# A change to a kernel

A Trainium2 kernel in raw Bass. Each change is traced through the code before it is run; then its result is given, and at the end why.

## The inputs

From the reference program:

~~~python
D_MODEL = 2048
BATCH = 1
SEQ = 256
DEPTH = 1
CHUNK = 64
N_META = 16
HEAD_DIM = 128
SB_HEADS = 8
FOX_HEADS = 8
SB_WIDTH = SB_HEADS * HEAD_DIM
FOX_WIDTH = FOX_HEADS * HEAD_DIM
MIX_WIDTH = SB_WIDTH + FOX_WIDTH
C_IN = 3 * SB_WIDTH + 4 * FOX_WIDTH + FOX_HEADS
Q_BLOCK = 128
PEER_HEADS = 8
PEER_TOPK = 16
N_KEYS = 128
N_EXPERTS = N_KEYS * N_KEYS
D_KEY = 256
PEER_BLOCK = 128
EPS = 1e-6
N_ATTN_HEADS = 8
ATTN_WIDTH = N_ATTN_HEADS * HEAD_DIM
MOBA_BLOCK = 256
MOBA_TOPK = 3
Q_CHUNK = 32
ROPE_THETA = 10000.0
SSM_WIDTH = D_MODEL // 2
SSM_GROUP = 16
SSM_GROUPS = SSM_WIDTH // SSM_GROUP
SSM_STATE = 64
FFN_HIDDEN = 5632
CONV_WIDTH = 3
N_BRANCHES = 2
N_MOD = 6
IN_WIDTH = 3 * ATTN_WIDTH + SSM_WIDTH + N_BRANCHES * D_MODEL
NEG_INF = -1e30
_drawn_inputs = setup_inputs
def setup_inputs(seed=0):
    out = dict(first_inputs(seed))
    for name, value in second_inputs(seed + 1).items():
        if name != "x":
            out[name + "_2"] = value
    return out
def setup_inputs(seed=0):
    import zlib
    import numpy as np
    out = dict(_drawn_inputs(seed))
    spreads = {}
    factors = {'fox_q_gain': 4.75,
     'fox_k_gain': 5.353,
     'sb_out_gain': 2.991,
     'fox_out_gain': 4.491,
     'norm_ffn': 2.714,
     'b_mod_2': 7.94,
     'norm1_g_2': 8.0,
     'q_norm_g_2': 8.0,
     'k_norm_g_2': 8.0,
     'ssm_lambda_re_2': 64.0,
     'ssm_lambda_im_2': 64.0,
     'ssm_log_dt_2': 64.0,
     'ssm_b_re_2': 64.0,
     'ssm_b_im_2': 64.0,
     'ssm_c_re_2': 64.0,
     'ssm_c_im_2': 64.0,
     'w_glu_2': 3.336,
     'b_glu_2': 196.793,
     'norm2_g_2': 8.0,
     'conv_b_2': 33.473}
    for name, (base, spread) in spreads.items():
        noise = np.random.default_rng([zlib.crc32(name.encode()), seed]).standard_normal(out[name].shape)
        drawn = base * np.exp(spread * noise) if base else spread * noise
        out[name] = __import__('jax').numpy.asarray(drawn.astype(out[name].dtype))
    for name, factor in factors.items():
        out[name] = (out[name] * factor).astype(out[name].dtype)
    return out
~~~

## The kernel

This version passes the check below. Parts that the changes do not touch are left out, as marked.

~~~python
from contextlib import ExitStack, contextmanager
import numpy as np
import concourse.bass as bass
from concourse import mybir
F32 = mybir.dt.float32
F32R = mybir.dt.float32r
I32 = mybir.dt.int32
U32 = mybir.dt.uint32
ALU = mybir.AluOpType
ACT = mybir.ActivationFunctionType
AX = mybir.AxisListType
P = 128
SEQ = 256
META = 16
KEYS = META + SEQ
D = 2048
KC = D // P
HEADS = 8
RING = 4
HALF = 1024
PAIRS = 2
SCALE = float(P) ** -0.5
EPS = 1e-6
TOPK = 16
GATED = 68
BESIDE = 128 - GATED
N_SUB = 128
SLOTS = HEADS * TOPK
FFN = 5632
FC = FFN // P
N_MOD = 6
MOD_FIRST = 3
MOD_RING = 4
QK_ROUNDS = (0, 8, 2, 10, 4, 12, 6, 14)
SCAN, HEADS_AT = 5, 45
FOX_AT, SB_AT = 21, 26
MOD_EARLY = 2
NEG = -1e30
LOWEST = -3.0e38
ROUND = 12582912.0
INV_2PI = 0.15915494309189535
TWO_PI_PARTS = (6.28125, 2029 / 2.0**20, 2 * np.pi - 6.28125 - 2029 / 2.0**20)
PI_BELOW = 3.1415925
STREAM = [("w_in", 112), ("w_out", 32), ("w_query", 32), ("peer_u", 256), ("peer_v", 256), ("w_in_2", 128),
          ("w_glu", 8), ("w_attn_br", 16), ("w_ssm_br", 16), ("w_out_2", 32), ("w_up", 176), ("w_down", 88)]
FIRST = {}
_n = 0
for _name, _halves in STREAM:
    FIRST[_name] = _n
    _n += _halves
TOTAL = _n
SPLITS = {"h": 4, "merged": 8, "h2": 12, "h3": 16, "ys0": 17, "ya": 18, "ys": 20, "m2": 24, "h4": 28}
class Steps:
    def __init__(self, eng, sem):
        self.eng, self.sem, self.done, self.turn = eng, sem, 0, 0
    def link(self, ins):
        ins.then_inc(self.sem, 1)
        self.done += 1
        self.eng.wait_ge(self.sem, self.turn + self.done)
    @contextmanager
    def loop(self, turns, links):
        with self.eng.Fori(0, turns) as i:
            before, self.turn = self.done, i * links
            yield i
            assert self.done - before == links, (self.done - before, links)
            self.turn = 0
            self.done = before + links * turns
def quarter(q):
    return slice(q * HALF // 2, (q + 1) * HALF // 2)
def build(nc, d, out):
    ctx = ExitStack()
    with ctx:
        def sb(name, shape, dt=F32):
            return ctx.enter_context(nc.sbuf_tensor(name, shape, dt))
        def sem(name):
            return ctx.enter_context(nc.semaphore(name))
        at = -(-nc.sbuf_base // 32) * 32
        arena = sb("arena", [P, 2 * KC * KEYS])
        hhi = nc.alloc_sbuf_tensor_at("hhi", [P, KC, KEYS], F32R, offset=at)
        hlo = nc.alloc_sbuf_tensor_at("hlo", [P, KC, KEYS], F32R, offset=at + KC * KEYS * 4)
        raw = sb("raw", [P, RING, HALF])
        whi = sb("whi", [P, PAIRS, HALF], F32R)
        wlo = sb("wlo", [P, PAIRS, HALF], F32R)
        at_big = -(-nc.sbuf_base // 32) * 32
# ... lines 85 to 93 left out
        causal = sb("causal", [P, 2, KEYS])
        vecs = sb("vecs", [P, 240])
        mod = sb("mod", [P, N_MOD * KC])
        gmod = sb("gmod", [P, KC])
        rstd = sb("rstd", [P, 2, KEYS])
        small = sb("small", [P, 44])
        late = sb("late", [P, 768])
        picked = late[:, :].rearrange("p (a b) -> p a b", a=3)
        convw = late[:, 0:352].rearrange("p (a b) -> p a b", a=4)
        posi = late[:, 352:608].bitcast(I32)
        lamp = late[:, 608:768].rearrange("p (a b) -> p a b", a=5)
        small_t = sb("small_t", [P, 10, 16])
        small2 = sb("small2", [P, 2, 32])
        idx = sb("idx", [P, 3, 16], U32)
        PS = ctx.enter_context(nc.psum_tensor("PS", [P, 8, 512], F32))
        def region(start, *shape):
            n = 1
            for s in shape:
                n *= s
            assert start + n <= 128 * SEQ
            v = big[:, start:start + n]
            if len(shape) == 1:
                return v
            names = "abcd"[:len(shape)]
            return v.rearrange(f"p ({' '.join(names)}) -> p {' '.join(names)}",
                               **{k: s for k, s in zip(names, shape)})
        V_MIX, V_SBG, V_FOXG, V_QG, V_KG, V_FFN = 0, 16, 24, 32, 33, 34
        V_N1, V_QG2, V_KG2, V_D, V_BGLU, V_N2, V_BMOD, V_C, V_FREQ, V_BF = 50, 66, 67, 68, 76, 84, 100, 196, 212, 213
# ... lines 122 to 126 left out
        x2 = region(128 * SEQ - KC * SEQ, KC, SEQ)
# ... lines 128 to 147 left out
        TAIL = 88
# ... lines 149 to 179 left out
        a2_p = [region(B2 + 1536 + 2560 * k, 2, 2, SEQ) for k in range(2)]
        a2_pt = [region(B2 + 2560 + 2560 * k, 2, 2, SEQ) for k in range(2)]
        ysh = nc.alloc_sbuf_tensor_at("ysh", [P, 8, SEQ], F32R, offset=at_big + 4 * (B2 + 6144))
        ysl = nc.alloc_sbuf_tensor_at("ysl", [P, 8, SEQ], F32R, offset=at_big + 4 * (B2 + 8192))
        glug = region(B2, 8, SEQ)
        mhi = nc.alloc_sbuf_tensor_at("mhi", [P, 8, SEQ], F32R, offset=at_big + 4 * 8 * SEQ)
        mlo = nc.alloc_sbuf_tensor_at("mlo", [P, 8, SEQ], F32R, offset=at_big + 4 * 16 * SEQ)
        mtmp = region(B2 + 2048, 2, SEQ)
        h2b = region(B2 + 2560, KC, SEQ)
        sqb = region(B2 + 6656, KC, SEQ)
        acc_t = region(0, 2, D)
        act = region(0, FC, SEQ)
        cva = region(B2, SEQ)
        cgt = region(B2 + 256, SEQ)
        keysx = region((TAIL - 8) * SEQ, D)
        raw_in = [sem(f"raw_in{s}") for s in range(RING)]
        hi_ready = sem("hi_ready")
        lo_ready = sem("lo_ready")
        quarters_used = sem("quarters_used")
        in_f32, in_hi, in_ready = sem("in_f32"), sem("in_hi"), sem("in_ready")
        stage_hi, stage_lo = sem("stage_hi"), sem("stage_lo")
        x1_saved, x1_back, x0_again = sem("x1_saved"), sem("x1_back"), sem("x0_again")
        banks_free = sem("banks_free")
        vecs_in = sem("vecs_in")
        x_in = [sem(f"x_in{g}") for g in range(4)]
# ... lines 205 to 210 left out
        squares_mid, squares_pv, squares_end = (sem("squares_" + n) for n in "mid pv end".split())
        sums = sem("sums")
        added_mid, added_end = sem("added_mid"), sem("added_end")
        var_ready = sem("var_ready")
        rstd_ready = sem("rstd_ready")
# ... lines 216 to 249 left out
        ang_ready, sin_ready, rot_sq, swapped, rot_done = (sem("r_" + n) for n in "ang sin sq swapped done".split())
        lam_in, lam_a, lam_b, lam_c, lam_d = (sem("l_" + n) for n in "in a b c d".split())
        bc_in = [sem(f"s5_bcin{s}") for s in range(2)]
        c_in = sem("s5_cin")
        bc_used, s5_lam, s5_raw, s5_u, s5_bu, s5_angr, s5_sinr, s5_x, s5_y, s5_ys, s5_gel = (
            sem("s5_" + n) for n in "bcused lam raw u bu ang sin x y ys gelu".split())
        glu_ready = sem("glu_ready")
        gated = sem("gated")
        m_done = sem("m_done")
        x3_ready = sem("x3_ready")
        up_pre, up_silu, act_ready = (sem("up_" + n) for n in "pre silu ready".split())
        acc_copied_a, acc_copied_v, acc_turned = sem("acc_copied_a"), sem("acc_copied_v"), sem("acc_turned")
        y_ready = sem("y_ready")
        y_out = sem("y_out")
        block = ctx.enter_context(nc.Block())
        @block.sync
        def _(sp):
            for g in range(4):
                sp.dma_start(x0[:, 4 * g:4 * g + 4, :], d["x"][:, 4 * g:4 * g + 4, :]).then_inc(x_in[g], 16)
            sp.dma_start(vecs[:, :], d["vecs"]).then_inc(vecs_in, 16)
            sp.dma_start(wf[:, :, :], d["w_f"]).then_inc(vecs_in, 16)
            for name, halves in STREAM:
                with sp.Fori(0, halves // RING) as g:
                    for s in range(RING):
                        sp.wait_ge(lo_ready, g * (2 * RING) + 2 * (FIRST[name] + s + 1))
                        sp.dma_start(raw[:, s, :], d[name][g * RING + s]).then_inc(raw_in[s], 16)
            for q in range(4):
                sp.wait_ge(y_ready, q + 1)
                sp.dma_start(out[:, 4 * q:4 * q + 4, :], x2[:, 4 * q:4 * q + 4, :]).then_inc(y_out, 16)
            sp.wait_ge(y_out, 64)
        @block.gpsimd
        def _(pool):
# ... lines 282 to 306 left out
            def add_square(h, total, one, squared, added):
                if 1 <= h < HEADS - 1:
                    pool.wait_ge(squared, h + 1)
                    pool.wait_ge(added, h - 1)
                    pool.tensor_tensor(total, total, one, ALU.add).then_inc(added, 1)
            for h in range(HEADS + 2):
                add_square(h, fox_sum, fox_sq, fa_squared, fa_added)
                add_square(h - 2, sb_sum, sb_sq, sb_squared, sb_added)
            pool.wait_ge(in_ready, SPLITS["h"] + 4)
            def add_tiles(of, squared, added):
                for n in range(1, KC - 1):
                    pool.wait_ge(squared, n + 1)
                    pool.wait_ge(added, n - 1)
                    pool.tensor_tensor(of[:, 0, :], of[:, 0, :], of[:, n, :], ALU.add).then_inc(added, 1)
# ... lines 321 to 330 left out
            pool.wait_ge(stage_lo, 48)
            with pool.Fori(MOD_FIRST, N_MOD) as part:
                for kc in range(KC):
                    pool.wait_ge(modw_used, part * KC + kc + 1)
                    pool.dma_start(modring_late[:, kc % MOD_RING, :],
                                   d["w_mod"][part * KC + kc]).then_inc(modw_in[kc % MOD_RING], 16)
            pool.wait_ge(stage_lo, N_SUB)
            pool.dma_start(cst[:, :, :, :], d["s5_c"]).then_inc(c_in, 16)
            for n in range(8):
                if n >= 2:
                    pool.wait_ge(bc_used, n - 1)
                pool.dma_start(bst[:, n % 2, :, :], d["s5_b"][n]).then_inc(bc_in[n % 2], 16)
            add_tiles(sqb, squares_end, added_end)
        @block.tensor
        def _(pe):
            def three(out, hi, lo, rhi, rlo, start, stop, **more):
                pe.matmul(out, hi, rhi, start=start, stop=False, **more)
                pe.matmul(out, hi, rlo, start=False, stop=False, **more)
                return pe.matmul(out, lo, rhi, start=False, stop=stop, **more)
            def dense(name, chunk0, width, turns=None, inputs=None):
                first, n = turns or (0, dict(STREAM)[name] // 8)
                if inputs is not None:
                    dense_turn(name, chunk0, width, first, inputs=inputs)
                    first += 1
                with pe.Fori(first, n) as g:
                    dense_turn(name, chunk0, width, g)
            def sum_squares(of, squared, added):
                pe.wait_ge(added, KC - 2)
                pe.matmul(PS[:, 7, 0:SEQ], ones[:, :], of[:, 0, :], start=True, stop=False)
                pe.wait_ge(squared, KC)
                pe.matmul(PS[:, 7, 0:SEQ], ones[:, :], of[:, KC - 1, :], start=False, stop=True).then_inc(sums, 1)
            def head_sums(of, width, bank):
                for i in range(4):
# ... lines 364 to 368 left out
            def spread_of(n):
                row = 32 * (n % 4) + n // 4
                return ident[:, row:row + 1].to_broadcast([P, P])
            def head_spread(n, bank, of):
                pe.wait_ge(head_rstd, 1)
                pe.matmul(PS[:, bank, 0:of.shape[-1]], spread_of(n), of,
                          start=True, stop=True).then_inc(head_wide, 1)
            def dense_turn(name, chunk0, width, g, after=None, inputs=None, halves=None):
                h0_ = FIRST[name]
                o = KEYS - width
                if True:
                    for c in range(4):
                        pe.wait_ge(banks_free, g * 4 + (chunk0 + c + 1))
                        for half in range(2):
                            for kc in range(8):
                                if kc % 4 == 0:
                                    pe.wait_ge(lo_ready, g * 16 + 2 * (RING + h0_ + 2 * c + half) + kc // 4 + 1)
                                    if inputs is not None and c == 0:
                                        pe.wait_ge(in_ready, inputs + 2 * half + kc // 4 + 1)
                                at_ = slice(kc * P, (kc + 1) * P)
                                hi, lo = (hhi[:, half * 8:, o:], hlo[:, half * 8:, o:]) if halves is None else halves[half]
                                last = three(PS[:, c, 0:width], whi[:, half, at_], wlo[:, half, at_], hi[:, kc, :], lo[:, kc, :],
                                             half == 0 and kc == 0, half == 1 and kc == 7)
                                if kc % 4 == 3:
                                    last.then_inc(quarters_used, 1)
                        if after is not None:
                            after(c)
            def dense_step(name, chunk0, c, inputs=None, width=SEQ):
                h0_ = FIRST[name]
                o = KEYS - width
# ... lines 399 to 424 left out
            def spread(name, turns, first, staged):
                h0_ = FIRST[name]
                def body(g, opening):
                    for b in range(4):
                        pe.wait_ge(stage_lo, g * 4 + (staged + b + 1))
                        for half in range(2):
                            if opening and b == 0 and half == 1:
                                pe.wait_ge(banks_free, 4 + 336 + 2 * FC)
                            for m in range(8):
                                if m % 4 == 0:
                                    pe.wait_ge(lo_ready, g * 16 + 2 * (RING + h0_ + 2 * b + half) + m // 4 + 1)
                                mm = half * 8 + m
                                at_ = slice(m * P, (m + 1) * P)
                                last = three(PS[:, (mm // 2 + 4) % 8, (mm % 2) * SEQ:(mm % 2 + 1) * SEQ], whi[:, half, at_],
                                             wlo[:, half, at_], hhi[:, b % 2, META:], hlo[:, b % 2, META:],
                                             opening and b == 0 and mm % 2 == 0, False, skip_group_check=True)
                                if m % 4 == 3:
                                    last.then_inc(quarters_used, 1)
                if first:
                    body(0, True)
                with pe.Fori(1 if first else 0, turns) as g:
                    body(g, False)
# ... lines 447 to 513 left out
            Z = ((0, 256, 0), (256, 400, 112), (400, 416, 240))
# ... lines 515 to 587 left out
            def narrow(c):
                return c < 8 or c >= 48 or (c >= 24 and c % 3 == 0)
# ... lines 590 to 627 left out
            def gate_sums(bank, rows, cols):
                for k in range(4):
                    last = pe.matmul(PS[:, bank, k * P:(k + 1) * P], rows[:, k, :], cols[:, k, :], start=True, stop=True)
                last.then_inc(gates_done, 1)
# ... lines 632 to 749 left out
            for c in range(64):
                dense_step("w_in_2", 216, c, SPLITS["h2"] if c == 0 else None)
                beside_in_2(c)
            pe.wait_ge(in_ready, SPLITS["ys0"])
            dense_half("w_glu", 280, 0, ysh, ysl, 2)
            pe.wait_ge(in_ready, SPLITS["ya"])
            pe.wait_ge(banks_free, 4 + 288)
            dense_half("w_attn_br", 288, 8)
            pe.wait_ge(in_ready, SPLITS["ys"])
            dense_half("w_ssm_br", 304, 0)
            for g in range(4):
                dense_turn("w_out_2", 320, SEQ, g, None, SPLITS["ys"] if g == 0 else None,
                           ((hhi[:, 8:, META:], hlo[:, 8:, META:]), (mhi, mlo)))
            sum_squares(sqb, squares_end, added_end)
            dense("w_up", 336, SEQ, inputs=SPLITS["m2"])
            spread("w_down", FC // 4, True, N_SUB)
        @block.scalar
        def _(sc):
            s = Steps(sc, act_steps)
            f = sc.activation
            def split(g, first, n):
                for k in range(2):
                    m = first + n + k
                    sc.wait_ge(raw_in[m % RING], g * 32 + 16 * (m // RING + 1))
                    for q in range(2):
                        sc.wait_ge(quarters_used, g * 16 + (2 * m + q + 1))
                        f(whi[:, m % PAIRS, quarter(q)], raw[:, m % RING, quarter(q)], ACT.Copy).then_inc(hi_ready, 1)
            def copy_out(name, chunk0, tiles, at, dst, func, width):
                with sc.Fori(0, tiles // 4) as g:
                    for k in range(4):
                        split(g, FIRST[name] + 2 * at, 2 * k + 2)
                        sc.wait_ge(quarters_used, g * 16 + 2 * (PAIRS + FIRST[name] + 2 * (at + k + 1)))
                        f(dst(g * 4 + (at + k)), PS[:, k, 0:width], func).then_inc(banks_free, 1)
            def copy_squares(name, dst, squares_to, width, turns=(0, 4)):
                with sc.Fori(*turns) as g:
                    for k in range(4):
                        split(g, FIRST[name], 2 * k + 2)
                        sc.wait_ge(quarters_used, g * 16 + 2 * (PAIRS + FIRST[name] + 2 * (k + 1)))
                        f(dst(g * 4 + k), PS[:, k, 0:width], ACT.Copy)
                        f(squares_to(g * 4 + k), PS[:, k, 0:width], ACT.Square).then_inc(banks_free, 1)
            def head_root(turn, width):
                sc.wait_ge(head_var, turn + 1)
                f(rstd[:, 0, 0:width], rstd[:, 0, 0:width], ACT.Sqrt).then_inc(head_rstd, 1)
            def split_only(name, tiles):
                with sc.Fori(0, tiles // 4) as g:
                    for k in range(4):
                        split(g, FIRST[name], 2 * k + 2)
            def split_input(n, src, base, group, o, shift=None):
                for k in range(src.shape[1] // group):
                    sc.wait_ge(in_f32, n + k + 1)
                    if shift is not None:
                        for c in range(base + k * group, base + (k + 1) * group):
                            i = f(hhi[:, c, o:], src[:, c - base, :], ACT.Identity, bias=shift(c))
                        i.then_inc(in_hi, 1)
                        continue
                    f(hhi[:, base + k * group:base + (k + 1) * group, o:], src[:, k * group:(k + 1) * group, :],
                      ACT.Copy).then_inc(in_hi, 1)
            def spread_in(name, turns, of, staged, last, lead=0, of_lead=None, beside=None):
                def body(g, end, of, to=None):
                    for k in range(4):
                        if not (end and k == 3):
                            sc.wait_ge(quarters_used, g * 16 + 2 * (PAIRS + FIRST[name] + 2 * k))
                            f(hhi[:, (k + 1) % 2, META:], to if to is not None and k == 3 else of(g * 4 + (k + 1)),
                              ACT.Copy).then_inc(stage_hi, 1)
                        if not (end and last and k == 3):
                            split(g, FIRST[name], 2 * k + 2)
                if lead:
                    f(hhi[:, 0, META:], of_lead(0), ACT.Copy).then_inc(stage_hi, 1)
                    with sc.Fori(0, lead - 1) as g:
                        body(g, False, of_lead)
                    body(lead - 1, False, of_lead, of(4 * lead))
                    sc.wait_ge(stage_lo, 4 * lead)
                    sc.dma_start(x2[:, :, :], d["x1"]).then_inc(x1_back, 16)
                if beside is not None:
                    for g in range(lead, 9):
                        body(g, False, of)
                        beside(g)
                    lead = 9
                with sc.Fori(lead, turns - 1) as g:
                    body(g, False, of)
                body(turns - 1, True, of)
            def root(n):
                sc.wait_ge(var_ready, n)
                f(rstd[:, 0, :], rstd[:, 0, :], ACT.Sqrt).then_inc(rstd_ready, 1)
# ... lines 834 to 953 left out
            def gelus(g, start, k):
                split(g, FIRST["peer_u"] + 2 * start, 2 * k + 2)
                sc.wait_ge(quarters_used, g * 16 + 2 * (PAIRS + FIRST["peer_u"] + 2 * (start + k + 1)))
                f(ga[:, g * 4 + (start + k), :], PS[:, k, 0:SEQ], ACT.Gelu).then_inc(banks_free, 1)
            def gelu_out(start, turns):
                with sc.Fori(0, turns) as g:
                    for k in range(4):
                        gelus(g, start, k)
# ... lines 962 to 1069 left out
            for c in range(64):
                beside_in_2(c)
                split(0, FIRST["w_in_2"], 2 * c + 2)
                sc.wait_ge(quarters_used, 2 * (PAIRS + FIRST["w_in_2"] + 2 * (c + 1)))
                if c == 8:
                    sc.wait_ge(mod_summed, 20 + 6)
# ... lines 1076 to 1078 left out
                if c < 8 or c >= 24:
                    f(p2[:, 24 + c if c < 8 else c - 8 if c < 32 else c, :], of, ACT.Copy).then_inc(banks_free, 1)
                else:
                    f(p2[:, c - 8, :], of, ACT.Copy)
                    f(p2[:, 24 + c, :], of, ACT.Square).then_inc(banks_free, 1)
            split_input(SPLITS["ys0"], p2[:, 0:8, :], 8, 8, META)
            def open_gate(n):
                f(p2[:, 32 + n, :], p2[:, 32 + n, :], ACT.Sigmoid).then_inc(gates_open, 1)
            for k in range(8):
                if k % 2 == 0:
                    split(0, FIRST["w_glu"], k + 2)
                sc.wait_ge(quarters_used, 2 * (PAIRS + FIRST["w_glu"] + k + 1))
                f(glug[:, k, :], PS[:, (k + 2) % 4, 0:SEQ], ACT.Sigmoid,
                  bias=vecs[:, V_BGLU + k:V_BGLU + k + 1]).then_inc(banks_free, 1)
                if k >= 4:
                    open_gate(k - 4)
            for k in range(16):
# ... lines 1096 to 1100 left out
                if k in (4, 5):
                    part = slice(4 * (k - 4), 4 * (k - 4) + 4)
                    sc.wait_ge(in_f32, SPLITS["ya"] + k - 3)
                    f(hhi[:, part, META:], p2[:, 24 + 4 * (k - 4):28 + 4 * (k - 4), :], ACT.Copy).then_inc(in_hi, 1)
            def merged_high(q):
                sc.wait_ge(in_f32, SPLITS["ys"] + q + 1)
                to = hhi[:, 8 + 4 * q:12 + 4 * q, META:] if q < 2 else mhi[:, 4 * q - 8:4 * q - 4, :]
                f(to, h2b[:, 4 * q:4 * q + 4, :], ACT.Copy).then_inc(in_hi, 1)
            for k in range(8):
                if k in (2, 4, 6):
                    merged_high(k // 2 - 1)
                split(0, FIRST["w_ssm_br"], 2 * k + 2)
            merged_high(3)
            with sc.Fori(0, 4) as g:
                for k in range(4):
                    split(g, FIRST["w_out_2"], 2 * k + 2)
                    sc.wait_ge(banks_free, g * 4 + (4 + 320 + k + 1))
                    f(sqb[:, g * 4 + k, :], x2[:, g * 4 + k, :], ACT.Square).then_inc(squares_end, 1)
            root(4)
            split_input(SPLITS["m2"], h2b, 0, 4, META, lambda c: mod[:, 48 + c:49 + c])
            def up_turn(g, end=False):
                for k in range(4):
                    if end and k == 3:
                        sc.wait_ge(quarters_used, 2 * (PAIRS + FIRST["w_down"] - 2) + 1)
                        f(hhi[:, 0, META:], act[:, 0, :], ACT.Copy).then_inc(stage_hi, 1)
                    split(g, FIRST["w_up"], 2 * k + 2)
                    sc.wait_ge(quarters_used, g * 16 + 2 * (PAIRS + FIRST["w_up"] + 2 * (k + 1)))
                    sc.wait_ge(act_ready, g * 2 + k // 2 + 1)
                    f(cva if k % 2 == 0 else cgt, PS[:, k, 0:SEQ], ACT.Identity,
                      scale=convw[:, 2, bass.ds(g * 4 + k, 1)], bias=convw[:, 3, bass.ds(g * 4 + k, 1)]).then_inc(up_pre, 1)
                    if k % 2 == 1:
                        sc.wait_ge(banks_free, g * 4 + (4 + 336 + k + 1))
                        f(cgt, cgt, ACT.Silu).then_inc(up_silu, 1)
            with sc.Fori(0, 21) as g:
                up_turn(g)
            up_turn(21, True)
            sc.wait_ge(act_ready, FC + 1)
            spread_in("w_down", FC // 4, lambda j: act[:, j, :], N_SUB, True)
        @block.vector
        def _(dv):
            s = Steps(dv, dve_steps)
            link = s.link
            def move(to, of):
                return dv.tensor_scalar(to, of, 1.0, None, ALU.mult)
            def hold():
                dv.memset(small[:, 30:31], 0.0)
            def split(g, first, n):
                for k in range(2):
                    m = first + n + k
                    for q in range(2):
                        dv.wait_ge(hi_ready, g * 16 + (2 * m + q + 1))
                        dv.tensor_tensor(wlo[:, m % PAIRS, quarter(q)], raw[:, m % RING, quarter(q)],
                                         whi[:, m % PAIRS, quarter(q)], ALU.subtract).then_inc(lo_ready, 1)
            def split_only(name, tiles):
                with dv.Fori(0, tiles // 4) as g:
                    for k in range(4):
                        split(g, FIRST[name], 2 * k + 2)
            def split_input(n, src, base, group, o):
                for k in range(src.shape[1] // group):
                    dv.wait_ge(in_hi, n + k + 1)
                    where = slice(base + k * group, base + (k + 1) * group)
                    dv.tensor_tensor(hlo[:, where, o:], src[:, k * group:(k + 1) * group, :], hhi[:, where, o:],
                                     ALU.subtract).then_inc(in_ready, 1)
            def spread_in(name, turns, of, staged, last, lead=0, of_lead=None, beside=None):
                def body(g, end, of, to=None, beside=None):
                    for k in range(4):
                        if not (end and k == 3):
                            dv.wait_ge(stage_hi, g * 4 + (staged + k + 2))
                            dv.tensor_tensor(hlo[:, (k + 1) % 2, META:],
                                             to if to is not None and k == 3 else of(g * 4 + (k + 1)), hhi[:, (k + 1) % 2, META:],
                                             ALU.subtract).then_inc(stage_lo, 1)
                        if not (end and last and k == 3):
                            split(g, FIRST[name], 2 * k + 2)
                        if beside is not None:
                            beside(g, k)
                if lead:
                    dv.wait_ge(stage_hi, staged + 1)
                    dv.tensor_tensor(hlo[:, 0, META:], of_lead(0), hhi[:, 0, META:], ALU.subtract).then_inc(stage_lo, 1)
                    with dv.Fori(0, lead - 1) as g:
                        body(g, False, of_lead)
                    body(lead - 1, False, of_lead, of(4 * lead))
                if beside is not None:
                    for g in range(lead, turns - 1):
                        body(g, False, of, None, beside)
                else:
                    with dv.Fori(lead, turns - 1) as g:
                        body(g, False, of)
                body(turns - 1, True, of)
            def normalise(turn, width, x, h, group0, gain, shift=None, bank=7):
                o = KEYS - width
                dv.wait_ge(sums, turn)
                link(dv.tensor_scalar(rstd[:, 1, 0:width], PS[:, bank, 0:width], 1.0 / D, EPS, ALU.mult, ALU.add))
                dv.reciprocal(rstd[:, 0, 0:width], rstd[:, 1, 0:width]).then_inc(var_ready, 1)
                def first_split(k):
                    m, q = k // 2, k % 2
                    dv.wait_ge(hi_ready, 2 * m + q + 1)
                    dv.tensor_tensor(wlo[:, m, quarter(q)], raw[:, m, quarter(q)], whi[:, m, quarter(q)],
                                     ALU.subtract).then_inc(lo_ready, 1)
                if turn == 1:
                    first_split(0)
                dv.wait_ge(rstd_ready, turn)
                def low(k):
                    dv.wait_ge(in_hi, group0 + k + 1)
                    if shift is None:
                        dv.tensor_tensor(hlo[:, 4 * k:4 * k + 4, o:], h[:, 4 * k:4 * k + 4, :], hhi[:, 4 * k:4 * k + 4, o:],
                                         ALU.subtract).then_inc(in_ready, 1)
                        return
                    for c in range(4 * k, 4 * k + 4):
                        i = dv.scalar_tensor_tensor(hlo[:, c, o:], h[:, c, :], shift(c), hhi[:, c, o:], ALU.add, ALU.subtract)
                    i.then_inc(in_ready, 1)
                for k in range(4):
                    for c in range(4 * k, 4 * k + 4):
                        i = dv.scalar_tensor_tensor(h[:, c, :], x[:, c, :], gain(c), rstd[:, 0, 0:width], ALU.mult, ALU.mult)
                    i.then_inc(in_f32, 1)
                    if turn == 1 and k < 3:
                        first_split(k + 1)
                    if k > 0:
                        low(k - 1)
                low(3)
            def head_variance(turn, width, bank=4):
                dv.wait_ge(head_sum, turn + 1)
                link(dv.tensor_scalar(rstd[:, 1, 0:width], PS[:, bank, 0:width], 1.0 / P, EPS, ALU.mult, ALU.add))
                dv.reciprocal(rstd[:, 0, 0:width], rstd[:, 1, 0:width]).then_inc(head_var, 1)
            def head_scale(n, bank, of, gain):
                dv.wait_ge(head_wide, n + 1)
                dv.scalar_tensor_tensor(of, of, gain, PS[:, bank, 0:of.shape[-1]], ALU.mult, ALU.mult).then_inc(qk_ready, 1)
# ... lines 1227 to 1264 left out
            def one_variance(part, of):
                link(dv.tensor_scalar(rstd[:, part, 0:SEQ], of, 1.0 / 1024, EPS, ALU.mult, ALU.add))
                dv.reciprocal(rstd[:, part, 0:SEQ], rstd[:, part, 0:SEQ]).then_inc(mvar, 1)
# ... lines 1268 to 1290 left out
            def sb_weights(h):
                dv.wait_ge(sb_after, h + 1)
                link(dv.tensor_tensor(sb_W, sb_W, PS[:, 5, 0:416], ALU.add))
                dv.tensor_tensor(sb_W, sb_W, cap, ALU.min).then_inc(sb_logw, 1)
# ... lines 1295 to 1464 left out
            def gate_late(c):
                n = 4 * (c - GATED)
                dv.wait_ge(gates_used, 4 + c - GATED)
                dv.tensor_tensor(ga[:, c, 0:n], ga[:, c, 0:n], scrap[:, 0:n], ALU.mult).then_inc(gelu_used, 1)
# ... lines 1469 to 1565 left out
            def turns_left(n):
                sin, cos = s5_sin[n % 2], s5_cos[n % 2]
                dv.wait_ge(s5_raw, n + 1)
                dv.scalar_tensor_tensor(sin, cos, -ROUND, sin, ALU.add, ALU.subtract).then_inc(s5_angr, 1)
# ... lines 1570 to 1604 left out
            def output(n):
                dv.wait_ge(s5_y, n + 1)
                u = p2[:, 24 + n, :]
                dv.scalar_tensor_tensor(u, u, vecs[:, V_D + n:V_D + n + 1], PS[:, 6, 0:SEQ], ALU.mult, ALU.add).then_inc(s5_ys, 1)
# ... lines 1609 to 1638 left out
            def heads_out(g):
                dv.wait_ge(ma_out, g + 1)
                move(p2[:, 2 * g:2 * g + 2, :], PS[:, 6, :].rearrange("p (a b) -> p a b", a=2)).then_inc(ma_free, 1)
            def beside_in_2(c):
# ... lines 1643 to 1681 left out
                if c == 59:
                    dv.wait_ge(in_hi, SPLITS["h3"] + 1)
                    dv.tensor_tensor(ysl[:, :, :], p2[:, 24:32, :], ysh[:, :, :], ALU.subtract).then_inc(in_ready, 1)
            dv.wait_ge(s5_lam, 1)
            for c in range(64):
# ... lines 1687 to 1693 left out
            for k in range(16):
# ... lines 1695 to 1700 left out
                if k in (6, 7):
                    part = slice(4 * (k - 6), 4 * (k - 6) + 4)
                    dv.wait_ge(in_hi, SPLITS["ya"] + k - 5)
                    dv.tensor_tensor(hlo[:, part, META:], p2[:, 24 + 4 * (k - 6):28 + 4 * (k - 6), :], hhi[:, part, META:],
                                     ALU.subtract).then_inc(in_ready, 1)
                dv.wait_ge(quarters_used, 2 * (PAIRS + FIRST["w_attn_br"] + k + 1))
                dv.wait_ge(gates_open, k + 1)
                dv.tensor_tensor(h2b[:, k, :], PS[:, k % 4, 0:SEQ], p2[:, 32 + k, :], ALU.mult).then_inc(banks_free, 1)
            dv.wait_ge(banks_free, 4 + 304)
            def merged_low(q):
                hi, lo = (t[:, 8 + 4 * q:12 + 4 * q, META:] if q < 2 else m[:, 4 * q - 8:4 * q - 4, :]
                          for t, m in ((hhi, mhi), (hlo, mlo)))
                dv.wait_ge(in_hi, SPLITS["ys"] + q + 1)
                dv.tensor_tensor(lo, h2b[:, 4 * q:4 * q + 4, :], hi, ALU.subtract).then_inc(in_ready, 1)
            for k in range(16):
                if k % 2 == 0:
                    split(0, FIRST["w_ssm_br"], k + 2)
                if k in (6, 10, 14):
                    merged_low((k - 6) // 4)
                dv.wait_ge(quarters_used, 2 * (PAIRS + FIRST["w_ssm_br"] + k + 1))
                dv.wait_ge(gates_open, 16 + k + 1)
                dv.tensor_tensor(mtmp[:, k % 2, :], PS[:, k % 4, 0:SEQ], p2[:, 48 + k, :], ALU.mult).then_inc(banks_free, 1)
                dv.wait_ge(banks_free, 4 + 304 + k + 1)
                i = dv.tensor_tensor(h2b[:, k, :], h2b[:, k, :], mtmp[:, k % 2, :], ALU.add)
                if k % 4 == 3:
                    i.then_inc(in_f32, 1)
                    dv.wait_ge(in_f32, SPLITS["ys"] + k // 4 + 1)
                else:
                    link(i)
            merged_low(3)
            with dv.Fori(0, 4) as g:
                for k in range(4):
                    split(g, FIRST["w_out_2"], 2 * k + 2)
                    dv.wait_ge(quarters_used, g * 16 + 2 * (PAIRS + FIRST["w_out_2"] + 2 * (k + 1)))
                    dv.scalar_tensor_tensor(x2[:, g * 4 + k, :], PS[:, k, 0:SEQ], mod[:, bass.ds(g * 4 + (32 + k), 1)],
                                            x2[:, g * 4 + k, :], ALU.mult, ALU.add).then_inc(banks_free, 1)
            dv.wait_ge(banks_free, 4 + 336)
            link(dv.scalar_tensor_tensor(gmod[:, :], mod[:, 64:80], 1.0, vecs[:, V_N2:V_N2 + KC], ALU.add, ALU.mult))
            normalise(4, SEQ, x2, h2b, SPLITS["m2"], lambda c: gmod[:, c:c + 1], lambda c: mod[:, 48 + c:49 + c])
            def up_turn(g, end=False):
                for k in range(4):
                    if end and k == 3:
                        dv.wait_ge(stage_hi, N_SUB + 1)
                        dv.tensor_tensor(hlo[:, 0, META:], act[:, 0, :], hhi[:, 0, META:], ALU.subtract).then_inc(stage_lo, 1)
                    split(g, FIRST["w_up"], 2 * k + 2)
                    dst = cva if k % 2 == 0 else cgt
                    dv.wait_ge(up_pre, g * 4 + (k + 1))
                    link(dv.scalar_tensor_tensor(dst[:, 1:], PS[:, k, 0:SEQ - 1], convw[:, 1, bass.ds(g * 4 + k, 1)],
                                                 dst[:, 1:], ALU.mult, ALU.add))
                    dv.scalar_tensor_tensor(dst[:, 2:], PS[:, k, 0:SEQ - 2], convw[:, 0, bass.ds(g * 4 + k, 1)],
                                            dst[:, 2:], ALU.mult, ALU.add).then_inc(banks_free, 1)
                    if k % 2 == 1:
                        dv.wait_ge(banks_free, g * 4 + (4 + 336 + k + 1))
                        dv.wait_ge(up_silu, g * 2 + (k // 2 + 1))
                        dv.tensor_tensor(act[:, g * 2 + k // 2, :], cva, cgt, ALU.mult).then_inc(act_ready, 1)
            with s.loop(21, 4) as g:
                up_turn(g)
            up_turn(21, True)
            spread_in("w_down", FC // 4, lambda j: act[:, j, :], N_SUB, True)
            for q in range(4):
                dv.wait_ge(quarters_used, 2 * (PAIRS + TOTAL) - 3 + q)
                for c in range(4 * q, 4 * q + 4):
                    i = dv.scalar_tensor_tensor(x2[:, c, :], PS[:, (c // 2 + 4) % 8, (c % 2) * SEQ:(c % 2 + 1) * SEQ],
                                                mod[:, 80 + c:81 + c], x2[:, c, :], ALU.mult, ALU.add)
                i.then_inc(y_ready, 1)
INPUTS = ("x", "vecs", "convw", "w_f", "keys", "pos", "lam", "s5_b", "s5_c", "w_mod") + tuple(n for n, _ in STREAM)
def kernel(x, meta_tokens, norm_mix, w_in, b_forget, fox_q_gain, fox_k_gain, sb_out_gain, fox_out_gain, w_out,
           norm_ffn, peer_w_query, peer_sub_keys, peer_u, peer_v, c_2, positions_2, w_mod_2, b_mod_2, norm1_g_2,
# ... lines 1769 to 1773 left out
    def columns(v):
        return np.asarray(v).reshape(-1, P).T
    def chunks(w):
        w = np.asarray(w).reshape(w.shape[0] // HALF, 8, P, w.shape[-1] // P, P)
        return w.transpose(3, 0, 2, 1, 4).reshape(-1, P, HALF)
    def rows_of(w):
        return w.reshape(-1, P, 2, HALF).transpose(0, 2, 1, 3).reshape(-1, P, HALF)
# ... lines 1781 to 1783 left out
    half = P // 2
# ... lines 1785 to 1787 left out
    vecs = [columns(v) for v in (norm_mix, sb_out_gain, fox_out_gain, fox_q_gain, fox_k_gain, norm_ffn, norm1_g_2,
                                 q_norm_g_2, k_norm_g_2, ssm_d_2, b_glu_2, norm2_g_2, b_mod_2, c_2)]
# ... lines 1790 to 1820 left out
    for part, (b, c) in enumerate(((ssm_b_re_2, ssm_c_re_2), (ssm_b_im_2, ssm_c_im_2))):
# ... lines 1822 to 1830 left out
    for name in INPUTS:
        a[name] = np.ascontiguousarray(a[name])
        drams[name] = nc.dram_tensor(name + "_dram", a[name].shape, mybir.dt.from_np(a[name].dtype),
                                     kind="ExternalInput").ap()
    y = nc.dram_tensor("y_dram", (P, KC, SEQ), F32, kind="ExternalOutput").ap()
    drams["x1"] = nc.dram_tensor("x1_dram", (P, KC, SEQ), F32, kind="Internal").ap()
# ... lines 1837 to 1840 left out
~~~

## The check

Each version is built for the chip and then run in the instruction-level simulator with its race detector on. The run must end, and the outputs must be finite and agree with the reference within bounds. A version can fail by a data race, a semaphore race, a deadlock, NaN or inf, wrong values, a read of memory that it has not written, or a refusal by the build. The simulator fills memory that was never written with NaN and refuses most reads of bytes that still belong to an earlier tile.

## Change 1, to the kernel above

~~~diff
--- before.py
+++ after.py
@@ -35,6 +35,7 @@
 SCAN, HEADS_AT = 5, 45
 FOX_AT, SB_AT = 21, 26
 MOD_EARLY = 2
+EARLY = 2
 NEG = -1e30
 LOWEST = -3.0e38
 ROUND = 12582912.0
@@ -58,8 +59,9 @@
         self.done += 1
         self.eng.wait_ge(self.sem, self.turn + self.done)
     @contextmanager
-    def loop(self, turns, links):
-        with self.eng.Fori(0, turns) as i:
+    def loop(self, turns, links, first=0):
+        with self.eng.Fori(first, turns) as i:
+            self.done -= first * links
             before, self.turn = self.done, i * links
             yield i
             assert self.done - before == links, (self.done - before, links)
@@ -103,6 +105,7 @@
         posi = late[:, 352:608].bitcast(I32)
         lamp = late[:, 608:768].rearrange("p (a b) -> p a b", a=5)
         small_t = sb("small_t", [P, 10, 16])
+        up_base = small_t[:, 0, 0:4 * EARLY]
         small2 = sb("small2", [P, 2, 32])
         idx = sb("idx", [P, 3, 16], U32)
         PS = ctx.enter_context(nc.psum_tensor("PS", [P, 8, 512], F32))
@@ -189,6 +192,7 @@
         sqb = region(B2 + 6656, KC, SEQ)
         acc_t = region(0, 2, D)
         act = region(0, FC, SEQ)
+        early = nc.alloc_sbuf_tensor_at("early", [P, 2, KC, KEYS], F32R, offset=at_big + 4 * 24 * SEQ)
         cva = region(B2, SEQ)
         cgt = region(B2 + 256, SEQ)
         keysx = region((TAIL - 8) * SEQ, D)
@@ -259,6 +263,8 @@
         x3_ready = sem("x3_ready")
         up_pre, up_silu, act_ready = (sem("up_" + n) for n in "pre silu ready".split())
         acc_copied_a, acc_copied_v, acc_turned = sem("acc_copied_a"), sem("acc_copied_v"), sem("acc_turned")
+        early_hi, early_lo, h_gained, h_plain, up_scaled, up_shifted = (
+            sem(n) for n in "early_hi early_lo h_gained h_plain up_scaled up_shifted".split())
         y_ready = sem("y_ready")
         y_out = sem("y_out")
         block = ctx.enter_context(nc.Block())
@@ -340,7 +346,17 @@
                 if n >= 2:
                     pool.wait_ge(bc_used, n - 1)
                 pool.dma_start(bst[:, n % 2, :, :], d["s5_b"][n]).then_inc(bc_in[n % 2], 16)
-            add_tiles(sqb, squares_end, added_end)
+            for n in range(KC):
+                pool.wait_ge(squares_end, n + 1)
+                if 1 <= n < KC - 1:
+                    pool.wait_ge(added_end, n - 1)
+                    pool.tensor_tensor(sqb[:, 0, :], sqb[:, 0, :], sqb[:, n, :], ALU.add).then_inc(added_end, 1)
+                pool.tensor_tensor(h2b[:, n, :], x2[:, n, :], gmod[:, n:n + 1].to_broadcast([P, SEQ]), ALU.mult).then_inc(h_gained, 1)
+            pool.wait_ge(rstd_ready, 4)
+            for k in range(4):
+                part = h2b[:, 4 * k:4 * k + 4, :]
+                pool.wait_ge(h_gained, 4 * k + 4)
+                pool.tensor_tensor(part, part, rstd[:, 0, 0:SEQ].unsqueeze(1).to_broadcast([P, 4, SEQ]), ALU.mult).then_inc(h_plain, 1)
         @block.tensor
         def _(pe):
             def three(out, hi, lo, rhi, rlo, start, stop, **more):
@@ -760,8 +776,26 @@
             for g in range(4):
                 dense_turn("w_out_2", 320, SEQ, g, None, SPLITS["ys"] if g == 0 else None,
                            ((hhi[:, 8:, META:], hlo[:, 8:, META:]), (mhi, mlo)))
-            sum_squares(sqb, squares_end, added_end)
-            dense("w_up", 336, SEQ, inputs=SPLITS["m2"])
+            def early_chunk(g, c):
+                pe.wait_ge(banks_free, 4 + 336 + 4 * g + c)
+                for kc in range(KC):
+                    half = kc // 8
+                    if kc % 4 == 0:
+                        pe.wait_ge(lo_ready, 2 * (RING + FIRST["w_up"] + 8 * g + 2 * c + half) + kc // 4 % 2 + 1)
+                    if g == 0 and c == 0 and (kc == 0 or kc >= 12):
+                        pe.wait_ge(early_lo, max(kc + 2, 13))
+                    at_ = slice(kc % 8 * P, (kc % 8 + 1) * P)
+                    last = three(PS[:, c, 0:SEQ + 2], whi[:, half, at_], wlo[:, half, at_], early[:, 0, kc, 0:SEQ + 2],
+                                 early[:, 1, kc, 0:SEQ + 2], kc == 0, kc == KC - 1)
+                    if kc % 4 == 3:
+                        last.then_inc(quarters_used, 1)
+            for g in range(EARLY):
+                for c in range(4):
+                    early_chunk(g, c)
+                    if g == 0 and c == 0:
+                        sum_squares(sqb, squares_end, added_end)
+            dense_turn("w_up", 336, SEQ, EARLY, inputs=SPLITS["m2"])
+            dense("w_up", 336, SEQ, (EARLY + 1, FC // 2))
             spread("w_down", FC // 4, True, N_SUB)
         @block.scalar
         def _(sc):
@@ -1111,27 +1145,42 @@
                     merged_high(k // 2 - 1)
                 split(0, FIRST["w_ssm_br"], 2 * k + 2)
             merged_high(3)
-            with sc.Fori(0, 4) as g:
-                for k in range(4):
-                    split(g, FIRST["w_out_2"], 2 * k + 2)
-                    sc.wait_ge(banks_free, g * 4 + (4 + 320 + k + 1))
-                    f(sqb[:, g * 4 + k, :], x2[:, g * 4 + k, :], ACT.Square).then_inc(squares_end, 1)
-            root(4)
-            split_input(SPLITS["m2"], h2b, 0, 4, META, lambda c: mod[:, 48 + c:49 + c])
-            def up_turn(g, end=False):
+            f(early[:, 0, :, SEQ:SEQ + 2], mod[:, 48:64].unsqueeze(2).to_broadcast([P, KC, 2]), ACT.Copy).then_inc(early_hi, 1)
+            for c in range(KC):
+                split(0, FIRST["w_out_2"], 2 * c + 2)
+                sc.wait_ge(banks_free, 4 + 320 + c + 1)
+                f(early[:, 0, c, 0:SEQ], x2[:, c, :], ACT.Copy, scale=gmod[:, c:c + 1]).then_inc(early_hi, 1)
+                f(sqb[:, c, :], x2[:, c, :], ACT.Square).then_inc(squares_end, 1)
+            def high_tiles(k):
+                sc.wait_ge(h_plain, k + 1)
+                for c in range(4 * k, 4 * k + 4):
+                    i = f(hhi[:, c, META:], h2b[:, c, :], ACT.Identity, bias=mod[:, 48 + c:49 + c])
+                i.then_inc(in_hi, 1)
+            def up_turn(g, end=False, early=False):
                 for k in range(4):
                     if end and k == 3:
                         sc.wait_ge(quarters_used, 2 * (PAIRS + FIRST["w_down"] - 2) + 1)
                         f(hhi[:, 0, META:], act[:, 0, :], ACT.Copy).then_inc(stage_hi, 1)
                     split(g, FIRST["w_up"], 2 * k + 2)
-                    sc.wait_ge(quarters_used, g * 16 + 2 * (PAIRS + FIRST["w_up"] + 2 * (k + 1)))
+                    if early and g == 0 and k == 0:
+                        root(4)
+                    if early and 3 <= 4 * g + k < 7:
+                        high_tiles(4 * g + k - 3)
+                    if early:
+                        sc.wait_ge(up_scaled, g * 4 + k + 1)
+                        f(PS[:, k, 0:SEQ], PS[:, k, 0:SEQ], ACT.Identity, bias=up_base[:, 4 * g + k:4 * g + k + 1]).then_inc(up_shifted, 1)
+                        sc.wait_ge(up_shifted, g * 4 + k + 1)
+                    else:
+                        sc.wait_ge(quarters_used, g * 16 + 2 * (PAIRS + FIRST["w_up"] + 2 * (k + 1)))
                     sc.wait_ge(act_ready, g * 2 + k // 2 + 1)
                     f(cva if k % 2 == 0 else cgt, PS[:, k, 0:SEQ], ACT.Identity,
                       scale=convw[:, 2, bass.ds(g * 4 + k, 1)], bias=convw[:, 3, bass.ds(g * 4 + k, 1)]).then_inc(up_pre, 1)
                     if k % 2 == 1:
                         sc.wait_ge(banks_free, g * 4 + (4 + 336 + k + 1))
                         f(cgt, cgt, ACT.Silu).then_inc(up_silu, 1)
-            with sc.Fori(0, 21) as g:
+            for g in range(EARLY):
+                up_turn(g, early=True)
+            with sc.Fori(EARLY, 21) as g:
                 up_turn(g)
             up_turn(21, True)
             sc.wait_ge(act_ready, FC + 1)
@@ -1151,10 +1200,11 @@
                         dv.wait_ge(hi_ready, g * 16 + (2 * m + q + 1))
                         dv.tensor_tensor(wlo[:, m % PAIRS, quarter(q)], raw[:, m % RING, quarter(q)],
                                          whi[:, m % PAIRS, quarter(q)], ALU.subtract).then_inc(lo_ready, 1)
-            def split_only(name, tiles):
-                with dv.Fori(0, tiles // 4) as g:
-                    for k in range(4):
-                        split(g, FIRST[name], 2 * k + 2)
+            def split_one(m):
+                for q in range(2):
+                    dv.wait_ge(hi_ready, 2 * m + q + 1)
+                    dv.tensor_tensor(wlo[:, m % PAIRS, quarter(q)], raw[:, m % RING, quarter(q)],
+                                     whi[:, m % PAIRS, quarter(q)], ALU.subtract).then_inc(lo_ready, 1)
             def split_input(n, src, base, group, o):
                 for k in range(src.shape[1] // group):
                     dv.wait_ge(in_hi, n + k + 1)
@@ -1728,22 +1778,51 @@
                 else:
                     link(i)
             merged_low(3)
-            with dv.Fori(0, 4) as g:
-                for k in range(4):
-                    split(g, FIRST["w_out_2"], 2 * k + 2)
-                    dv.wait_ge(quarters_used, g * 16 + 2 * (PAIRS + FIRST["w_out_2"] + 2 * (k + 1)))
-                    dv.scalar_tensor_tensor(x2[:, g * 4 + k, :], PS[:, k, 0:SEQ], mod[:, bass.ds(g * 4 + (32 + k), 1)],
-                                            x2[:, g * 4 + k, :], ALU.mult, ALU.add).then_inc(banks_free, 1)
+            link(dv.scalar_tensor_tensor(gmod[:, :], mod[:, 64:80], 1.0, vecs[:, V_N2:V_N2 + KC], ALU.add, ALU.mult))
+            dv.wait_ge(early_hi, 1)
+            dv.tensor_tensor(early[:, 1, :, SEQ:SEQ + 2], mod[:, 48:64].unsqueeze(2).to_broadcast([P, KC, 2]),
+                             early[:, 0, :, SEQ:SEQ + 2], ALU.subtract).then_inc(early_lo, 1)
+            def early_low(c):
+                dv.wait_ge(early_hi, c + 2)
+                dv.scalar_tensor_tensor(early[:, 1, c, 0:SEQ], x2[:, c, :], gmod[:, c:c + 1], early[:, 0, c, 0:SEQ],
+                                        ALU.mult, ALU.subtract).then_inc(early_lo, 1)
+            for c in range(KC):
+                split_one(FIRST["w_out_2"] + 2 * c + 2)
+                if c > 0:
+                    early_low(c - 1)
+                split_one(FIRST["w_out_2"] + 2 * c + 3)
+                dv.wait_ge(quarters_used, 2 * (PAIRS + FIRST["w_out_2"] + 2 * (c + 1)))
+                dv.scalar_tensor_tensor(x2[:, c, :], PS[:, c % 4, 0:SEQ], mod[:, 32 + c:33 + c], x2[:, c, :],
+                                        ALU.mult, ALU.add).then_inc(banks_free, 1)
             dv.wait_ge(banks_free, 4 + 336)
-            link(dv.scalar_tensor_tensor(gmod[:, :], mod[:, 64:80], 1.0, vecs[:, V_N2:V_N2 + KC], ALU.add, ALU.mult))
-            normalise(4, SEQ, x2, h2b, SPLITS["m2"], lambda c: gmod[:, c:c + 1], lambda c: mod[:, 48 + c:49 + c])
-            def up_turn(g, end=False):
+            early_low(KC - 1)
+            def up_variance():
+                dv.wait_ge(sums, 4)
+                link(dv.tensor_scalar(rstd[:, 1, 0:SEQ], PS[:, 7, 0:SEQ], 1.0 / D, EPS, ALU.mult, ALU.add))
+                dv.reciprocal(rstd[:, 0, 0:SEQ], rstd[:, 1, 0:SEQ]).then_inc(var_ready, 1)
+            def low_tiles(k):
+                dv.wait_ge(in_hi, SPLITS["m2"] + k + 1)
+                for c in range(4 * k, 4 * k + 4):
+                    i = dv.scalar_tensor_tensor(hlo[:, c, META:], h2b[:, c, :], mod[:, 48 + c:49 + c], hhi[:, c, META:],
+                                                ALU.add, ALU.subtract)
+                i.then_inc(in_ready, 1)
+            def up_turn(g, end=False, early=False):
                 for k in range(4):
                     if end and k == 3:
                         dv.wait_ge(stage_hi, N_SUB + 1)
                         dv.tensor_tensor(hlo[:, 0, META:], act[:, 0, :], hhi[:, 0, META:], ALU.subtract).then_inc(stage_lo, 1)
                     split(g, FIRST["w_up"], 2 * k + 2)
                     dst = cva if k % 2 == 0 else cgt
+                    if early:
+                        c = 4 * g + k
+                        if c == 0:
+                            up_variance()
+                            dv.wait_ge(rstd_ready, 4)
+                        if c >= 4:
+                            low_tiles(c - 4)
+                        dv.wait_ge(quarters_used, 2 * (PAIRS + FIRST["w_up"] + 2 * (c + 1)))
+                        dv.tensor_copy(up_base[:, c:c + 1], PS[:, k, SEQ:SEQ + 1])
+                        dv.tensor_tensor(PS[:, k, 0:SEQ], PS[:, k, 0:SEQ], rstd[:, 0, 0:SEQ], ALU.mult).then_inc(up_scaled, 1)
                     dv.wait_ge(up_pre, g * 4 + (k + 1))
                     link(dv.scalar_tensor_tensor(dst[:, 1:], PS[:, k, 0:SEQ - 1], convw[:, 1, bass.ds(g * 4 + k, 1)],
                                                  dst[:, 1:], ALU.mult, ALU.add))
@@ -1753,7 +1832,9 @@
                         dv.wait_ge(banks_free, g * 4 + (4 + 336 + k + 1))
                         dv.wait_ge(up_silu, g * 2 + (k // 2 + 1))
                         dv.tensor_tensor(act[:, g * 2 + k // 2, :], cva, cgt, ALU.mult).then_inc(act_ready, 1)
-            with s.loop(21, 4) as g:
+            for g in range(EARLY):
+                up_turn(g, early=True)
+            with s.loop(21, 4, EARLY) as g:
                 up_turn(g)
             up_turn(21, True)
             spread_in("w_down", FC // 4, lambda j: act[:, j, :], N_SUB, True)
~~~

### Trace

1. The hunks, in order.
- `EARLY = 2`. `Steps.loop` gains `first`.
- `up_base = small_t[:, 0, 0:8]`. `early` is F32R [P, 2, 16, 272] at element 6144 of `big`. Six semaphores are added.
- Pool: the `sqb` adds, `h2b = x2*gmod` (`h_gained`), then `h2b *= rstd` (`h_plain`).
- PE: `early_chunk` runs 8 chunks of `w_up` with width 258 in banks 0..3, `sum_squares` runs after the first, then `dense_turn` at g=2 and `dense` over 3..21.
- ACT: writes `early` hi and `sqb`; `high_tiles`; early turns that shift PSUM.
- DVE: `split_only` goes and `split_one` comes; `gmod` moves earlier; `early_low`, `up_variance`, `low_tiles`, PSUM scaling; `s.loop(21, 4, EARLY)`.

2. `Steps.loop`. Let `done` = D on entry. Inside, done = D-8 and turn = i*4. At i=2 the first link waits 8+D-8+1 = D+1, at i=3 D+5, and at i=20 the last link waits 80+D-8+4 = D+76. On exit, done = D-8+84 = D+76, which is 19 trips of 4. One link per k gives 4, so the assert holds. The extra link in `up_variance` falls in an unrolled turn.

3. Where does `early` lie? 2*16*272 = 8704 elements, 6144..14848, tiles 24..57. `mhi`/`mlo` end at tile 24. `act` is tiles 0..43, and the early turns write only tiles 0..3; tile 24 comes at g=12, long after PE's last early read. The printed reads of `p2` reach tile 63. The definitions of `B2` and `p2` are not printed. `sqb` ends at B2+10752, which has to stay below x2's start at 28672 in the passing code. The visible layout fits B2 just above `p2`, and `early` ends within the 64 tiles.

4. Is `p2` still being read when ACT first writes `early`? That write follows `merged_high(3)`, which waits `in_f32` at SPLITS["ys"]+4. DVE raises it at k=15, after `dv.wait_ge(banks_free, 4 + 304 + k + 1)` covers the last read of `p2[:, 48 + k, :]`. Reads of `p2[:, 32 + k, :]` are earlier. DVE's own lo write comes later still. Closed.

5. The w_out_2 loop, with banks_free carrying an offset of 4. For c=0: PE finishes chunk 0, ACT splits halves 2,3, DVE's `split_one` takes half 2, then half 3, waits for the quarters of chunk 0, updates x2[0] and raises banks_free to 325. ACT waits 325 and writes `early[0,0]` (early_hi 2) and sqb[0]. For c=1: DVE's `early_low(0)` waits early_hi 2, raised in ACT's previous trip. For c=15: the splits cover halves 32,33, which are w_up 0,1. After the loop `early_low(15)` waits 17 = 1+16. `split_one` waits 2m+q+1, as `split` does with g=0. No cycle.

6. `gmod` is written by DVE under `link`. ACT reads it after banks_free 325, raised later by DVE; Pool reads it after squares_end, raised by ACT after that. Both are ordered. The shift `mod[:, 48:64]` was written earlier by DVE (left out); ACT has passed `in_f32` from DVE.

7. Does PE read `early` before it is written? Chunk 0 waits banks_free 340. At kc=0 it waits early_lo 13, meaning the shift columns and tiles 0..11; kc=12 waits 14, kc=15 waits 17. DVE had waited on early_hi for each tile, so hi is ordered too. Columns 256 and 257 are written in both halves. Width 258 fits one 512-column bank. Start is at kc=0 and stop at kc=15; four quarters are raised at kc 3, 7, 11, 15. The lo_ready index matches `dense_turn`.

8. Pool. For n=0 there is no add; n=1 waits added 0; n=14 waits 13, giving 14 adds, which is what `sum_squares` wants (KC-2). `h2b[:, 0]` is overwritten after squares_end 1. Can `merged_low(3)` still read h2b? PE waits in_ready ys+4 in chunk 0 of w_out_2, DVE waits that chunk's quarters before raising banks_free 325, and ACT waits 325. Closed. The in-place product waits h_gained 4k+4 and rstd_ready 4. All Pool operands are SBUF and its own 16 partitions per core, so the Trainium skill's GPSIMD page warning on cores reading others' partitions does not apply.

9. Early turn g=0, k=0. ACT splits halves 2,3 after PE's chunk 0, then `root(4)` waits var_ready. DVE splits, waits sums 4 (PE, after chunk 0; Pool's adds need only ACT squares already issued), raises var_ready, waits rstd_ready 4. It waits for the quarters, copies column 256 to `up_base`, scales the bank, and raises up_scaled 1. ACT shifts, waits up_shifted 1, and convolves; DVE waits up_pre 1, and banks_free becomes 341. PE's chunk 1 waits exactly 341. It needs halves 2,3, already split. For k=1 ACT's split waits on PE's chunk 1, which follows DVE's k=0. Serial but live; the last early chunk, 7, waits 347 and chunk 6 supplies it.

10. Is any bank touched by two engines at once? PE cannot start chunk n before chunk n-1 is freed, and bank k passes PE, DVE, ACT, DVE under up_scaled and up_pre. The DVE product has one PSUM input, and all PSUM writes are 4-byte. Bank 7 passes from PE to DVE by `sums`. The `up_base` copy has no increment of its own but precedes the incrementing product on DVE's strict FIFO queue, the chain on which `normalise` also puts one increment on the last of four. `small_t` has room for 8 of 16 columns; its other printed uses are not visible.

11. `high_tiles` runs at chunks 3, 4, 5, 6 and `low_tiles` at 4, 5, 6, 7. low(3) at chunk 7 waits in_hi 28, supplied at chunk 6. ACT's wait on h_plain follows its own `root(4)`, so Pool can proceed. hhi and hlo have no PE reader, since w_out_2 is finished. PE's turn 2 waits in_ready 25..28, raised by DVE before it waits on chunk 7. Its banks wait is 345, matching freed chunk 4. Turns 3..21 then run in Fori; 22 turns in all, so `spread` still sees 4+336+88.

12. Values. PS = W(x2*gmod), times rstd, plus W*shift from column 256: algebraically the old product with the normalised input. Zero padding of the convolution is unchanged because the shift is in PS before the taps. The hi/lo split is relative, so skipping the norm costs little accuracy.

13. Removed items: in_f32 loses its last four increments, and the waits on them (`split_input` m2) are gone. A DVE `split_only` call appears in no printed line; left-out lines cannot be judged. A pointer scale on `ACT.Copy` is within what the Trainium skill's ScalarE activation-tables page gives: scale as an immediate or a per-partition pointer. rstd is not rewritten after Pool reads it.

14. No fault was followed to a failure. The riskiest new access is ACT's first write of `early` over `p2`, closed by `sc.wait_ge(in_f32, SPLITS["ys"] + q + 1)`. Next is PE's read of `early`, closed by `pe.wait_ge(early_lo, max(kc + 2, 13))`. The remaining risk is in unseen lines (layout, `small_t`, the semaphore total). The forecast is a pass.

Verdict before the run: it passes the check (chance of passing: 86 in 100).

### Result

The version passed the check.

## Why change 1 passed

A near version was refused by the build:

~~~text
ValueError: I-1152: Engine Pool is invalid for TensorScalarPtr instruction. Must be DVE. A scalar_tensor_tensor runs only on the Vector engine (DVE), and the compiler refuses the program. Use nc.vector.scalar_tensor_tensor
  line 1913, in kernel: build(nc, drams, y)
  line 286, in build: @block.gpsimd
  line 352, in _: i = pool.scalar_tensor_tensor(h2b[:, c, :], x2[:, c, :], gmod[:, c:c + 1], rstd[:, 0, 0:SEQ], ALU.mult, ALU.mult)
~~~

From that version to this one (the hunks that bear on the fault; 2 others are left out):

~~~diff
--- before.py
+++ after.py
@@ -264,6 +264,6 @@
         up_pre, up_silu, act_ready = (sem("up_" + n) for n in "pre silu ready".split())
         acc_copied_a, acc_copied_v, acc_turned = sem("acc_copied_a"), sem("acc_copied_v"), sem("acc_turned")
-        early_hi, early_lo, h_plain, up_scaled, up_shifted = (
-            sem(n) for n in "early_hi early_lo h_plain up_scaled up_shifted".split())
+        early_hi, early_lo, h_gained, h_plain, up_scaled, up_shifted = (
+            sem(n) for n in "early_hi early_lo h_gained h_plain up_scaled up_shifted".split())
         y_ready = sem("y_ready")
         y_out = sem("y_out")
@@ -347,10 +347,15 @@
                     pool.wait_ge(bc_used, n - 1)
                 pool.dma_start(bst[:, n % 2, :, :], d["s5_b"][n]).then_inc(bc_in[n % 2], 16)
-            add_tiles(sqb, squares_end, added_end)
+            for n in range(KC):
+                pool.wait_ge(squares_end, n + 1)
+                if 1 <= n < KC - 1:
+                    pool.wait_ge(added_end, n - 1)
+                    pool.tensor_tensor(sqb[:, 0, :], sqb[:, 0, :], sqb[:, n, :], ALU.add).then_inc(added_end, 1)
+                pool.tensor_tensor(h2b[:, n, :], x2[:, n, :], gmod[:, n:n + 1].to_broadcast([P, SEQ]), ALU.mult).then_inc(h_gained, 1)
             pool.wait_ge(rstd_ready, 4)
-            for c in range(KC):
-                i = pool.scalar_tensor_tensor(h2b[:, c, :], x2[:, c, :], gmod[:, c:c + 1], rstd[:, 0, 0:SEQ], ALU.mult, ALU.mult)
-                if c % 4 == 3:
-                    i.then_inc(h_plain, 1)
+            for k in range(4):
+                part = h2b[:, 4 * k:4 * k + 4, :]
+                pool.wait_ge(h_gained, 4 * k + 4)
+                pool.tensor_tensor(part, part, rstd[:, 0, 0:SEQ].unsqueeze(1).to_broadcast([P, 4, SEQ]), ALU.mult).then_inc(h_plain, 1)
         @block.tensor
         def _(pe):
~~~

The easiest place to break was the new Pool work on `h2b`, which needs a gain per partition and `rstd` per column. The near version did both in one `pool.scalar_tensor_tensor(h2b[:, c, :], x2[:, c, :], gmod[:, c:c + 1], rstd[:, 0, 0:SEQ], ...)`. The build refused it: "Engine Pool is invalid for TensorScalarPtr instruction. Must be DVE". That rule comes from the message.

The passing version uses two `pool.tensor_tensor` products with broadcast operands, all in SBUF. The first stands in the `squares_end` loop, which ACT raises after `banks_free`, so `x2` and `gmod` are already written. The second waits `rstd_ready` 4 and `h_gained` 4k+4, so the in-place product follows its four tiles. `h_plain` then releases `high_tiles`.

The other risks close in the code. ACT's first write of `early` follows `merged_high(3)` and so `in_f32` at 20+4 = 24, after the last printed read of `p2`. PE's first early chunk waits `early_lo` 13, then 14 to 17 for tiles 12 to 15. Each early chunk waits for all earlier ones to be freed, `up_scaled` and `up_pre` pass its bank between DVE and ACT, and `up_shifted` orders ACT's shift before ACT's own read of it.

The trace in hindsight. The forecast was right. Steps 4, 7, 8 and 9 decided it: `in_f32` 24, `early_lo` 13 to 17, 14 adds, and a live chain from `banks_free` 340 to 347. Step 8 noted that Pool's operands are SBUF and that each core stays on its own 16 partitions; it did not ask whether the Pool instruction form is allowed, which is exactly what the near version failed on. Step 3 inferred the place of `B2`, and steps 10 and 13 leaned on left-out lines for `small_t` and `split_only`. The pass settles those doubts for the check, and the pointer scale on `ACT.Copy` for the build; no chip run is shown.

To carry over. When elementwise work moves from DVE to Pool, check the instruction form as well as the memory: `scalar_tensor_tensor` is refused on Pool, while two `tensor_tensor` products with broadcast operands built here, given a semaphore wait between the in-place pair.
